# A change to a kernel

A Trainium2 kernel in Tile for eight cores. Each change is traced through the code before it is run; then its result is given, and at the end why.

## The inputs

From the reference program:

~~~python
D_MODEL = 2048
BATCH = 1
SEQ = 256
DEPTH = 1
SSM_EXPAND = 2
D_INNER = SSM_EXPAND * D_MODEL
SSM_HEAD_DIM = 64
SSM_HEADS = D_INNER // SSM_HEAD_DIM
SSM_GROUPS = 8
SSM_HEADS_PER_GROUP = SSM_HEADS // SSM_GROUPS
SSM_STATE = 128
SSM_CONV = 4
SSM_CHUNK = 256
D_XBC = D_INNER + 2 * SSM_GROUPS * SSM_STATE
ATTN_HEAD_DIM = 128
ATTN_HEADS = D_MODEL // ATTN_HEAD_DIM
D_ATTN = ATTN_HEADS * ATTN_HEAD_DIM
MOBA_BLOCK = 256
MOBA_TOPK = 3
MOBA_QCHUNK = 32
REL_BUCKETS = 32
REL_MAX_DIST = 128
D_FF = 5632
FFN_CONV = 3
EPS = 1e-6
IN_SPLITS = (D_INNER, D_XBC, SSM_HEADS, D_ATTN, D_ATTN, D_ATTN, 2 * D_MODEL)
D_IN_PROJ = sum(IN_SPLITS)
kernel_name = "hybrid_ssd_moba_convffn"
_drawn_inputs = setup_float32
def setup_float32(seed: int = 0) -> dict:
    key = jax.random.key(0)
    ks = jax.random.split(key, 24)
    f32 = jnp.float32
    def nrm(k, shape, scale):
        return jax.random.normal(k, shape, f32) * scale
    dt0 = jnp.exp(jax.random.uniform(ks[5], (DEPTH, SSM_HEADS), f32, math.log(1e-3), math.log(1e-1)))
    return {
        "x": nrm(ks[0], (BATCH, SEQ, D_MODEL), 1.0),
        "attn_norm_w": 1.0 + nrm(ks[1], (DEPTH, D_MODEL), 0.02),
        "w_in": nrm(ks[2], (DEPTH, D_MODEL, D_IN_PROJ), D_MODEL ** -0.5),
        "b_gate": nrm(ks[3], (DEPTH, 2 * D_MODEL), 0.02),
        "ssm_conv_w": nrm(ks[4], (DEPTH, SSM_CONV, D_XBC), SSM_CONV ** -0.5),
        "ssm_conv_b": nrm(ks[6], (DEPTH, D_XBC), 0.02),
        "ssm_dt_bias": dt0 + jnp.log(-jnp.expm1(-dt0)),
        "ssm_a_log": jnp.log(jax.random.uniform(ks[7], (DEPTH, SSM_HEADS), f32, 1.0, 16.0)),
        "ssm_d": 1.0 + nrm(ks[8], (DEPTH, SSM_HEADS), 0.1),
        "ssm_norm_w": 1.0 + nrm(ks[9], (DEPTH, D_INNER), 0.02),
        "q_norm_w": 1.0 + nrm(ks[10], (DEPTH, ATTN_HEAD_DIM), 0.02),
        "k_norm_w": 1.0 + nrm(ks[11], (DEPTH, ATTN_HEAD_DIM), 0.02),
        "rel_bias": nrm(ks[12], (REL_BUCKETS, ATTN_HEADS), 0.5),
        "w_ssm_out": nrm(ks[13], (DEPTH, D_INNER, D_MODEL), D_INNER ** -0.5),
        "w_attn_out": nrm(ks[14], (DEPTH, D_ATTN, D_MODEL), D_ATTN ** -0.5),
        "w_out": nrm(ks[15], (DEPTH, D_MODEL, D_MODEL), D_MODEL ** -0.5),
        "ffn_norm_w": 1.0 + nrm(ks[16], (DEPTH, D_MODEL), 0.02),
        "w_up": nrm(ks[17], (DEPTH, D_MODEL, 2 * D_FF), D_MODEL ** -0.5),
        "ffn_conv_w": nrm(ks[18], (DEPTH, FFN_CONV, 2 * D_FF), FFN_CONV ** -0.5),
        "ffn_conv_b": nrm(ks[19], (DEPTH, 2 * D_FF), 0.02),
        "w_down": nrm(ks[20], (DEPTH, D_FF, D_MODEL), D_FF ** -0.5),
    }
def setup_float32(seed=0):
    import zlib
    import numpy as np
    out = dict(_drawn_inputs(seed))
    spreads = {}
    factors = {'attn_norm_w': 3.18,
     'b_gate': 8.0,
     'ssm_conv_b': 3.889,
     'ssm_norm_w': 5.463,
     'q_norm_w': 8.0,
     'k_norm_w': 8.0,
     'ffn_norm_w': 4.356,
     'ffn_conv_b': 4.303,
     'ssm_d': 42.442}
    for name, (base, spread) in spreads.items():
        noise = np.random.default_rng([zlib.crc32(name.encode()), seed]).standard_normal(out[name].shape)
        drawn = base * np.exp(spread * noise) if base else spread * noise
        out[name] = __import__('jax').numpy.asarray(drawn.astype(out[name].dtype))
    for name, factor in factors.items():
        out[name] = (out[name] * factor).astype(out[name].dtype)
    return out
def setup_inputs():
    return {k: jnp.asarray(v).astype(jnp.bfloat16) for k, v in setup_float32(0).items()}
~~~

## The kernel

This version passes the check below. Parts that the changes do not touch are left out, as marked.

~~~python
import math
import ml_dtypes
import numpy as np
import concourse.bass as bass
from concourse import mybir
AX = ("core_a", "core_b", "hbm")
F32 = mybir.dt.float32
BF = mybir.dt.bfloat16
ACT = mybir.ActivationFunctionType
ALU = mybir.AluOpType
D = 2048
S = 256
KT = 16
NEG = -1e30
EPS = 1e-6
OFF_Z, OFF_X = 0, 4096
OFF_B, OFF_C = 8192, 9216
# ... lines 18 to 41 left out
def _consts():
# ... lines 43 to 48 left out
    sel = np.zeros((128, 8, 128), np.float32)
# ... lines 50 to 52 left out
    oh = np.zeros((128, 384), np.float32)
# ... lines 54 to 66 left out
def kernel(tc, ins, outs):
    nc = tc.nc
    V, A, P, T, SY = nc.vector, nc.scalar, nc.gpsimd, nc.tensor, nc.sync
# ... lines 70 to 72 left out
    d_big = nc.inline_tensor(c_big, name="c_big")
    d_f = nc.inline_tensor(c_f, name="c_f")
    ps_ = SY.partition_id()
    pp_ = P.partition_id()
    def cols(w, off, n, stride):
        return w[0][:, bass.ds(ps_ * stride + off, n)].rearrange("(k p) n -> p k n", p=128)
    from contextlib import ExitStack
    with ExitStack() as root:
        root.enter_context(tc.manual_schedule(engines={mybir.EngineType.PE, mybir.EngineType.Activation, mybir.EngineType.DVE, mybir.EngineType.Pool}))
        const = root.enter_context(tc.tile_pool(name="const", bufs=1))
        wts = root.enter_context(tc.tile_pool(name="wts", bufs=1))
        exch = root.enter_context(tc.tile_pool(name="exch", bufs=1))
        keep = root.enter_context(tc.tile_pool(name="keep", bufs=1))
        dram = root.enter_context(tc.tile_pool(name="dram", bufs=1, space=bass.MemoryType.DRAM))
        pmm = root.enter_context(tc.tile_pool(name="pmm", bufs=4, space=bass.MemoryType.PSUM))
        paux = root.enter_context(tc.tile_pool(name="paux", bufs=4, space=bass.MemoryType.PSUM))
        def mm_ps(name):
            return pmm.tile([128, 512], F32, tag="mm", name=name)
        def aux_ps(name, dt=F32):
            return paux.tile([128, 512 if dt == F32 else 1024], dt, tag="aux", name=name)
        ph1 = ExitStack()
        p1 = ph1.enter_context(tc.tile_pool(name="p1", bufs=1))
        p0 = ph1.enter_context(tc.tile_pool(name="p0", bufs=1))
        chain = []
        def after(inst, dep, why):
            tc.add_manual_dep(inst.ins, dep.ins.name, mybir.DependencyInfo(mybir.DependencyClass.Sync, mybir.DependencyReason.DATA), reason=why)
        def wdma(dst, src, depth=3):
            d = SY.dma_start(out=dst, in_=src)
            if len(chain) >= depth:
                after(d, chain[-depth], "bounded weight prefetch depth")
            chain.append(d)
            return d
        cbf = const.tile([128, 384], BF, name="cbf")
        A.dma_start(out=cbf[:], in_=d_bf[:, :])
        ident, ones, maskneg = cbf[:, 0:128], cbf[:, 128:256], cbf[:, 256:384]
        x = p0.tile([128, 2, D], BF, name="x", offset=0)
        xin = ins["x"][0].rearrange("(t p) n -> p t n", p=128)
        v1 = const.tile([16, 128], BF, name="v1")
        A.dma_start(out=v1[:], in_=ins["attn_norm_w"][0].rearrange("(k p) -> k p", p=128))
# ... lines 112 to 132 stand in the diff
        w_dt = const.tile([128, KT, 8], BF, name="w_dt")
        w_xs = wt(0, [128, KT, 512], "w_xs")
        w_b = wt(16384, [128, KT, 128], "w_b")
        w_c = wt(20480, [128, KT, 128], "w_c")
        w_z = wt(24576, [128, KT, 512], "w_z")
        w_q = wt(40960, [128, KT, 256], "w_q")
        w_k = wt(49152, [128, KT, 256], "w_k")
        w_v = wt(57344, [128, KT, 256], "w_v")
# ... lines 141 to 165 stand in the diff
        ssq = p1.tile([128, 2, 2], F32, name="ssq")
        rx = p1.tile([128, 2], F32, name="rx")
        junk = p0.tile([128, 2, 1024], BF, name="junk", offset=8192)
# ... lines 169 to 187 stand in the diff
        A.activation(junk[:, 0, :], x[:, 0, 1024:2048], ACT.Square, accum_out=ssq[:, 0, 1:2])
        A.activation(junk[:, 0, :], x[:, 1, 1024:2048], ACT.Square, accum_out=ssq[:, 1, 1:2])
# ... lines 190 to 227 stand in the diff
            V.tensor_scalar(rxl[:, t, :], ones_f, rx[:, t:t + 1], None, ALU.mult)
        e1s = exch.tile([128, 8, 4, S], BF, name="e1s", offset=0)
        e1a = exch.tile([128, 8, 2, S], BF, name="e1a", offset=16384)
        ctx1 = tc.collective(replica_groups=GROUPS, shared_outs=[e1s[:], e1a[:]], sems=2)
        cc = ctx1.__enter__()
        xsT = p1.tile([128, 4, S], BF, name="xsT")
        bcT = p1.tile([128, 2, S], BF, name="bcT")
        vav = const.tile([128, 40], F32, name="vav")
        cvw = lambda k, j: vav[:, 8 * k + j:8 * k + j + 1]
        cvb = lambda j: vav[:, 32 + j:33 + j]
        def proj(w, ps):
            for k in range(KT):
                T.matmul(ps, lhsT=w(k), rhs=hT[:, k, :], start=(k == 0), stop=(k == KT - 1))
        def conv_a(ps):
            u0 = p1.tile([128, S], F32, tag="u0", name="u0", bufs=4)
            V.tensor_tensor(u0[:], ps, rbx[:], ALU.mult)
            return u0
        def conv_b(j, u0):
            acc = p1.tile([128, S], F32, tag="acc", name="acc", bufs=3)
            A.activation(acc[:], u0[:], ACT.Identity, bias=cvb(j), scale=cvw(3, j))
            return acc
        def conv_c(j, u0, acc):
            for sh in (1, 2, 3):
                V.scalar_tensor_tensor(acc[:, sh:S], u0[:, 0:S - sh], cvw(3 - sh, j), acc[:, sh:S], ALU.mult, ALU.add)
        pxs = [mm_ps(f"ps_xs{j}") for j in range(4)]
        for q in range(4):
# ... lines 254 to 281 stand in the diff
        dtA = p1.tile([128, 2, 8], F32, name="dtA")
        aneg = p1.tile([128, 8], F32, name="aneg")
        for t in range(2):
            V.scalar_tensor_tensor(dtr[:, t, :], pdt[:, 8 * t:8 * t + 8], rx[:, t:t + 1], dtb[:, 0, :], ALU.mult, ALU.add)
        V.scalar_tensor_tensor(dte[:], dtr[:], -1.0, dtr[:], ALU.mult, ALU.min)
# ... lines 287 to 330 stand in the diff
            for t in range(2):
                T.transpose(psp[:, 128 * t:128 * t + 128], spl[:, t, :], ident)
            V.tensor_copy(splT[:], psp[:, 0:S])
        def small_x(t):
            pxx = aux_ps(f"ps_X{t}", BF)
            for j in range(4):
                T.transpose(pxx[:, j * 128:(j + 1) * 128], xsT[:, j, t * 128:(t + 1) * 128], ident)
            for j in range(4):
                dst = xpad[:, t, j, :].rearrange("p (q e) -> p q e", q=4)[:, 0::3, :]
                src = pxx[:, j * 128:(j + 1) * 128].rearrange("p (q e) -> p q e", q=2)
                V.tensor_tensor(dst, src, dt[:, t, 2 * j:2 * j + 2].unsqueeze(2).to_broadcast([128, 2, 64]), ALU.mult)
        cbt = p1.tile([128, 384], BF, name="cbt")
        def small_cb():
            pcb = aux_ps("ps_cb")
            T.matmul(pcb[:, 0:256], lhsT=bcT[:, 0, 0:128], rhs=bcT[:, 1, :], start=True, stop=True)
            T.matmul(pcb[:, 256:384], lhsT=bcT[:, 0, 128:256], rhs=bcT[:, 1, 128:256], start=True, stop=True)
            V.tensor_copy(cbt[:], pcb[:, 0:384])
# ... lines 348 to 355 left out
        def small_tz():
            for h in range(2):
                V.tensor_copy(tabb[:, h, :], tab[:, h:h + 1].to_broadcast([128, 128]))
            for h in range(2):
                ptz = aux_ps(f"ps_tz{h}")
                T.matmul(ptz[:, 0:384], lhsT=tabb[:, h, :], rhs=oh, start=True, stop=True)
                V.tensor_copy(tz[:, h, :], ptz[:, 0:384])
            for h in range(2):
                P.dma_start(out=tzd[h].rearrange("(p n) -> p n", p=128), in_=tz[:, h, :])
            for h in range(2):
                P.dma_start(out=bt[:, h, :], in_=tzd[h, 127:127 + 128 * 383].rearrange("(p r) -> p r", r=383)[:, 0:256])
        def small_vc():
            pvc = aux_ps("ps_vc", BF)
            T.transpose(pvc[:, 0:4], vc[0:4, :], ident[0:4, 0:4])
            V.tensor_copy(nrw[:, 0:4], pvc[:, 0:4])
            V.tensor_copy(dcf[:], dcol[:])
            V.tensor_scalar(wbc[:, 0, :], qkb[:, 0, :], 128.0 ** -0.5, None, ALU.mult)
            V.tensor_copy(wbc[:, 1, :], qkb[:, 1, :])
        ex = p0.tile([128, 8, 384], BF, name="ex", offset=0)
        mx = p0.tile([128, 8, 384], BF, name="mx", offset=10240)
        def decay(h):
            pa = aux_ps(f"ps_al{h}")
            T.matmul(pa[:, 0:256], lhsT=sel[:, h * 128:(h + 1) * 128], rhs=splT[:], start=True, stop=False)
            T.matmul(pa[:, 0:128], lhsT=ident, rhs=maskneg, start=False, stop=True)
            T.matmul(pa[:, 256:384], lhsT=sel[:, h * 128:(h + 1) * 128], rhs=splT[:, 128:256], start=True, stop=False)
# ... lines 381 to 387 stand in the diff
        V.tensor_tensor(rx2[:], rx[:], rx[:], ALU.mult)
        V.tensor_scalar(rx2[:], rx2[:], 1.0 / 128, None, ALU.mult)
        qn = [p1.tile([128, 4, 128], F32, name=f"qn{t}") for t in range(2)]
        qhl = [p1.tile([128, 2, 4, 128], BF, name=f"qhl{t}") for t in range(2)]
        qkT = p1.tile([128, 2, 4, S], BF, name="qkT")
        vtok = p1.tile([128, 2, 256], BF, name="vtok")
        pqk = [None, None]
        def tokproj(t, w, ps):
            for k in range(KT):
                T.matmul(ps, lhsT=hT[:, k, t * 128:(t + 1) * 128], rhs=w[:, k, :], start=(k == 0), stop=(k == KT - 1))
        def qk_sq(t, h):
            A.activation(sqj[:], pqk[t][:, h * 128:(h + 1) * 128], ACT.Square, accum_out=qs[:, t, h:h + 1])
        def qk_norm(t):
            V.tensor_scalar(qs[:, t, :], qs[:, t, :], rx2[:, t:t + 1], EPS, ALU.mult, ALU.add)
            rsqrt(qs[:, t, :], qs[:, t, :], 4)
            V.tensor_scalar(qs[:, t, :], qs[:, t, :], rx[:, t:t + 1], None, ALU.mult)
            for h in range(4):
                V.scalar_tensor_tensor(qn[t][:, h, :], pqk[t][:, h * 128:(h + 1) * 128], qs[:, t, h:h + 1], wbc[:, h // 2, :], ALU.mult, ALU.mult)
            A.activation(qhl[t][:, 0], qn[t][:], ACT.Copy)
            V.tensor_tensor(qhl[t][:, 1], qn[t][:], qhl[t][:, 0], ALU.subtract)
# ... lines 408 to 417 left out
        def ssm_y(j):
            py = aux_ps(f"ps_y{j}")
            for q in range(2):
                h = 2 * j + q
                T.matmul(py[:, 0:256], lhsT=xpad[:, 0, j, q * 128:(q + 1) * 128], rhs=mx[:, h, 0:256], start=(q == 0), stop=False)
                T.matmul(py[:, 128:256], lhsT=xpad[:, 1, j, q * 128:(q + 1) * 128], rhs=mx[:, h, 256:384], start=False, stop=(q == 1))
            V.scalar_tensor_tensor(yz[:, j, :], xsT[:, j, :], dcf[:, j:j + 1], py[:, 0:256], ALU.mult, ALU.add)
            V.tensor_tensor(yz[:, j, :], yz[:, j, :], sz[:, j, :], ALU.mult)
            A.activation(ysq[:, j, :], yz[:, j, :], ACT.Square)
        sz = p1.tile([128, 4, S], BF, name="sz")
        pz = [mm_ps(f"ps_z{j}") for j in range(4)]
        def z_quarter(q):
            for j in range(4):
# ... lines 431 to 468 stand in the diff
                T.matmul(pyn[:, t:t + 1], lhsT=ysq[:, j, t * 128:(t + 1) * 128], rhs=ones[:, 0:1], start=(j == 0), stop=(j == 3))
# ... lines 470 to 491 stand in the diff
        for t in range(2):
            A.activation(vtok[:, t, :], pv[:, 256 * t:256 * t + 256], ACT.Copy, scale=rx[:, t:t + 1])
        gate = keep.tile([128, 2, 2, S], BF, name="gate")
        hbg = const.tile([128, 4], F32, name="hbg")
        fnc = const.tile([128, 2], F32, name="fnc")
        fnw = lambda j: fnc[:, j:j + 1]
        def small_vg():
            pvg = aux_ps("ps_vg", BF)
            T.transpose(pvg[:, 0:6], vg[:], ident[0:6, 0:6])
            V.tensor_scalar(hbg[:], pvg[:, 0:4], 0.5, None, ALU.mult)
            V.tensor_copy(fnc[:], pvg[:, 4:6])
        def gate_mm(b, m):
            ps = mm_ps(f"ps_g{b}{m}")
# ... lines 505 to 507 left out
            gr = p1.tile([128, S], F32, tag="u0", name="gr", bufs=4)
# ... lines 509 to 581 left out
        fcw = lambda k, j: vbv[:, 16 * k + j:16 * k + j + 1]
# ... lines 583 to 591 left out
        w_d0 = wt(63744, [128, 6, 6, 256], "w_d0")
        w_u0 = wt(82176, [128, 5, 1408], "w_u0")
        w_d1 = wt(0, [128, 2, 6, 256], "w_d1")
        kpn = lambda w: w[0].rearrange("(k p) n -> p k n", p=128)
        for q in range(4):
            wdma(w_so[:, 8 * q:8 * q + 8, :], kpn(ins["w_ssm_out"])[:, 8 * q:8 * q + 8, :])
        for q in range(2):
            wdma(w_ao[:, 8 * q:8 * q + 8, :], kpn(ins["w_attn_out"])[:, 8 * q:8 * q + 8, :])
        for q in range(2):
            wdma(w_o[:, 8 * q:8 * q + 8, :], kpn(ins["w_out"])[:, 8 * q:8 * q + 8, :])
        w_up = ins["w_up"]
        for (dst, k0, kn) in ((w_u0, 0, 3), (w_u0, 3, 2), (w_u1, 5, 3), (w_u1, 8, 3), (w_u1, 11, 3), (w_u1, 14, 2)):
            kb = 0 if dst is w_u0 else 5
            d = dst[:, k0 - kb:k0 - kb + kn, :]
            src = lambda off, n: w_up[0][:, bass.ds(ps_ * 704 + off, n)].rearrange("(k p) n -> p k n", p=128)[:, k0:k0 + kn, :]
            wdma(d[:, :, 0:704], src(0, 704))
# ... lines 608 to 617 stand in the diff
        e3 = [p2.tile([128, 8, 2, HV], BF, name=f"e3{i}") for i in range(2)]
        e3s = p2.tile([128, 8, 4], BF, name="e3s")
        ctx2 = tc.collective(replica_groups=GROUPS, shared_outs=[e2[0][:], e2[1][:], e3[0][:], e3[1][:], e3s[:]], sems=5)
        cc = ctx2.__enter__()
        ypay = [p2.tile([128, 2, HV], BF, name=f"ypay{i}") for i in range(2)]
        hpay = [p2.tile([128, 2, HV], BF, name=f"hpay{i}") for i in range(2)]
        spay = p2.tile([128, 4], BF, name="spay")
        x1 = keep.tile([128, 2, S], F32, name="x1")
        HB = "R p m f -> S p R m f"
        for hf in range(2):
            ts_ = slice(hf * HV, hf * HV + HV)
            pop = [mm_ps(f"ps_op{hf}{m}") for m in range(2)]
# ... lines 630 to 633 left out
            for m in range(2):
                for k in range(16):
                    T.matmul(pop[m][:, 128:256], lhsT=w_ao[:, k, m * 128:(m + 1) * 128], rhs=e1a[:, k // 2, k % 2, ts_], start=(k == 0), stop=(k == 15))
                t1 = p2.tile([128, HV], F32, tag="t1", name="t1", bufs=2)
                t2 = p2.tile([128, HV], F32, tag="t2", name="t2", bufs=2)
                V.tensor_tensor(t1[:], pop[m][:, 0:128], gate[:, 0, m, ts_], ALU.mult)
                V.tensor_tensor(t2[:], pop[m][:, 128:256], gate[:, 1, m, ts_], ALU.mult)
                V.tensor_tensor(ypay[hf][:, m, :], t1[:], t2[:], ALU.add)
            inc = cc.remote_dma_broadcast_einops(e2[hf][:], ypay[hf][:], remote_sem=cc.sems[hf], repeat=HB)
            cc.wait_inc(cc.sems[hf], inc, acquire=[e2[hf][:]])
        sqx = p2.tile([128, 2, S], BF, name="sqx")
        for hf in range(2):
            ts_ = slice(hf * HV, hf * HV + HV)
            for m in range(2):
                ps = mm_ps(f"ps_wo{hf}{m}")
# ... lines 649 to 658 stand in the diff
        for i in range(2):
            P.memset(apay[i][0][64:128, 0, :], 0.0)
        pb = p2.tile([128, 11, S + 2], F32, name="pb")
        P.memset(pb[:, :, 0:2], 0.0)
        rb = p2.tile([128, S], F32, name="rb")
# ... lines 664 to 666 left out
        def up_mm(hf, i):
            j = JO[i]
            ps = mm_ps(f"ps_u{hf}_{j}") if i % 2 == 0 else aux_ps(f"ps_u{hf}_{j}")
            for k in range(KT):
                lw = w_u0[:, k, j * 128:(j + 1) * 128] if k < 5 else w_u1[:, k - 5, j * 128:(j + 1) * 128]
                T.matmul(ps[:, 0:HV], lhsT=lw, rhs=e3[hf][:, k // 2, k % 2, :], start=(k == 0), stop=(k == KT - 1))
            return ps
        def up_post(hf, i, ps):
            j = JO[i]
            o = 2 + hf * HV
# ... lines 677 to 688 stand in the diff
                sg[j] = g
            elif j > 5:
                pc, sl = PIECE[j - 6]
                P.tensor_tensor(apay[hf][pc][:, sl, :], sg[j - 6][:], ua[:], ALU.mult)
                if j in (7, 10):
                    send_act(hf, pc)
            else:
                g = p2.tile([128, HV], F32, tag="sg", name="sg", bufs=4)
                A.activation(g[0:64, :], ua[0:64, :], ACT.Silu)
                up = p2.tile([128, HV], F32, tag="up5", name="up5", bufs=2)
                A.activation(up[0:64, :], ua[64:128, :], ACT.Copy)
                V.tensor_tensor(apay[hf][0][0:64, 0, :], g[0:64, :], up[0:64, :], ALU.mult)
        pend = []
        pend2 = []
        def drain(n_keep):
# ... lines 704 to 710 stand in the diff
            if i == 0:
                pq = aux_ps("ps_sx")
                for hf in range(2):
                    for m in range(2):
                        T.matmul(pq[:, hf:hf + 1], lhsT=sqx[:, m, hf * HV:hf * HV + HV], rhs=ones[:, 0:1], start=(m == 0), stop=(m == 1))
                V.tensor_copy(spay[:, 0:2], pq[:, 0:2])
                V.tensor_tensor(spay[:, 2:4], pq[:, 0:2], spay[:, 0:2], ALU.subtract)
# ... lines 718 to 722 left out
        ssx = p2.tile([128, 2], F32, name="ssx")
# ... lines 724 to 727 left out
        for t in range(2):
            V.tensor_scalar(rbl[:, t, :], ones_f, ssx[:, t:t + 1], None, ALU.mult)
        prb = aux_ps("ps_rb")
        for t in range(2):
            T.matmul(prb[:, t * 128:(t + 1) * 128], lhsT=rbl[:, t, :], rhs=ident_f, start=True, stop=True)
        A.activation(rb[:], prb[:, 0:S], ACT.Copy)
        def send_act(hf, pc):
            inc = cc.remote_dma_broadcast_einops(e4[hf][pc][:], apay[hf][pc][:], remote_sem=cc.sems[2 * hf + pc], repeat=HB)
            cc.wait_inc(cc.sems[2 * hf + pc], inc, acquire=[e4[hf][pc][:]])
        for i in range(6, 11):
            pend.append((0, i, up_mm(0, i)))
            drain(4)
        for i in range(11):
# ... lines 741 to 747 stand in the diff
            for m in range(2):
                T.matmul(po[:, m * 128:(m + 1) * 128], lhsT=x1[:, m, ts_], rhs=ident_f, start=(m == 0), stop=False)
            for pc in range(2):
                for r in range(8):
                    wd = w_d0[:, r] if r < 6 else w_d1[:, r - 6]
                    for j in range(6):
                        if PIECE[j][0] == pc:
                            n = 128 if j < 5 else 64
                            T.matmul(po[:, 0:256], lhsT=e4[hf][pc][0:n, r, PIECE[j][1], :], rhs=wd[0:n, j, :], start=False, stop=(pc == 1 and r == 7 and j == 4))
            ob = p2.tile([128, 256], BF, tag="ob", name="ob", bufs=2)
            A.activation(ob[:], po[:, 0:256], ACT.Copy)
            inc = cc.remote_dma_broadcast_einops(e5[hf][:], ob[:], remote_sem=cc.sems[4 + hf], repeat="R p f -> S p R f")
            cc.wait_inc(cc.sems[4 + hf], inc, acquire=[e5[hf][:]])
            SY.dma_start(out=out[0, ts_, :], in_=e5[hf][:].rearrange("p r f -> p (r f)"))
        ctx3.__exit__(None, None, None)
~~~

## The check

Each version is built for the chip and then run in the instruction-level simulator with its race detector on. The run must end, and the outputs must be finite and agree with the reference within bounds. A version can fail by a data race, a semaphore race, a deadlock, NaN or inf, wrong values, a read of memory that it has not written, or a refusal by the build. The simulator fills memory that was never written with NaN and refuses most reads of bytes that still belong to an earlier tile. Tile gives a tile its slot at its first write; tiles of one tag take their slots in the order in which the code first writes them, while other ready work may be reordered; a deadlock over slots is found when the kernel is built. The race detector takes semaphore waits and drains, with what follows from them, as order. Queue order serves between TensorE's matmuls and transposes, except in the row-tile case below; on another engine it does not order a compute instruction's write after an earlier compute instruction's read, whatever the distance. It also counts as data races, when nothing orders them, two engines on one PSUM bank and 32-partition quadrant, reads included; two matmuls from different row tiles of one tiling mode into one bank and quadrant; and two Pool instructions in which different Q7 cores both read or both write the same 16 partitions, the cores being counted from each operand's start partition. A wait on an engine's compute instruction covers its earlier compute instructions. Most reads of SBUF or PSUM bytes last written under another tensor's name are refused, padding included.

## Change 1, to the kernel above

~~~diff
--- before.py
+++ after.py
@@ -112,21 +112,61 @@
         for hf in range(2):
             for t in range(2):
                 SY.dma_start(out=x[:, t, hf * 1024:(hf + 1) * 1024], in_=xin[:, t, hf * 1024:(hf + 1) * 1024])
+        cf = const.tile([128, 384], F32, name="cf")
+        A.dma_start(out=cf[:], in_=d_f[:, :])
+        ident_f, triu_f, ones_f = cf[:, 0:128], cf[:, 128:256], cf[:, 256:384]
         va = const.tile([6, 5, 128], BF, name="va")
+        dtb = const.tile([128, 2, 8], BF, name="dtb")
         cw = ins["ssm_conv_w"][0]
         cb_ = ins["ssm_conv_b"][0]
-        P.dma_start(out=va[0:4, 0:4, :], in_=cw[:, bass.ds(pp_ * 512, 512)].rearrange("k (j p) -> j k p", p=128))
-        P.dma_start(out=va[4:5, 0:4, :], in_=cw[:, bass.ds(pp_ * 128 + 4096, 128)].rearrange("k (j p) -> j k p", p=128))
-        P.dma_start(out=va[5:6, 0:4, :], in_=cw[:, bass.ds(pp_ * 128 + 5120, 128)].rearrange("k (j p) -> j k p", p=128))
-        P.dma_start(out=va[0:4, 4, :], in_=cb_[bass.ds(pp_ * 512, 512)].rearrange("(j p) -> j p", p=128))
-        P.dma_start(out=va[4:5, 4, :], in_=cb_[bass.ds(pp_ * 128 + 4096, 128)].rearrange("(j p) -> j p", p=128))
-        P.dma_start(out=va[5:6, 4, :], in_=cb_[bass.ds(pp_ * 128 + 5120, 128)].rearrange("(j p) -> j p", p=128))
-        cf = const.tile([128, 384], F32, name="cf")
-        P.dma_start(out=cf[:], in_=d_f[:, :])
-        ident_f, triu_f, ones_f = cf[:, 0:128], cf[:, 128:256], cf[:, 256:384]
-        dtb = const.tile([128, 2, 8], BF, name="dtb")
-        P.dma_start(out=dtb[:, 0, :], in_=ins["ssm_dt_bias"][0].partition_broadcast(128))
-        P.dma_start(out=dtb[:, 1, :], in_=ins["ssm_a_log"][0].partition_broadcast(128))
+        vc = const.tile([8, 128], BF, name="vc")
+        qkb = const.tile([128, 2, 128], BF, name="qkb")
+        tab = const.tile([128, 2], BF, name="tab")
+        cbig = const.tile([128, 1408], BF, name="cbig")
+        dcol = const.tile([128, 4], BF, name="dcol")
+        sel, oh = cbig[:, 0:1024], cbig[:, 1024:1408]
+        vg = const.tile([6, 128], BF, name="vg")
+        xsl = p1.tile([128, 2, 256], BF, name="xsl")
+        vb = const.tile([11, 4, 128], BF, name="vb")
+        bg = ins["b_gate"][0]
+        fw = ins["ffn_conv_w"][0]
+        fb = ins["ffn_conv_b"][0]
+        P.memset(tab[:], 0.0)
+        P.memset(tab[32:64, :], NEG)
+        dsk = ins["ssm_d"][0].rearrange("(j q) -> q j", q=2)
+        smalls_ = [
+            (va[0:4, 0:4, :], cw[:, bass.ds(ps_ * 512, 512)].rearrange("k (j p) -> j k p", p=128)),
+            (va[4:5, 0:4, :], cw[:, bass.ds(ps_ * 128 + 4096, 128)].rearrange("k (j p) -> j k p", p=128)),
+            (va[5:6, 0:4, :], cw[:, bass.ds(ps_ * 128 + 5120, 128)].rearrange("k (j p) -> j k p", p=128)),
+            (va[0:4, 4, :], cb_[bass.ds(ps_ * 512, 512)].rearrange("(j p) -> j p", p=128)),
+            (va[4:5, 4, :], cb_[bass.ds(ps_ * 128 + 4096, 128)].rearrange("(j p) -> j p", p=128)),
+            (va[5:6, 4, :], cb_[bass.ds(ps_ * 128 + 5120, 128)].rearrange("(j p) -> j p", p=128)),
+            (dtb[:, 0, :], ins["ssm_dt_bias"][0].partition_broadcast(128)),
+            (dtb[:, 1, :], ins["ssm_a_log"][0].partition_broadcast(128)),
+            (cbig[:], d_big[:, :]),
+            (tab[0:32, :], ins["rel_bias"][:, :]),
+            (dcol[0:64, :], dsk[0].partition_broadcast(64)),
+            (dcol[64:128, :], dsk[1].partition_broadcast(64)),
+            (vc[0:4, :], ins["ssm_norm_w"][0].rearrange("(j p) -> j p", p=128)),
+            (qkb[:, 0, :], ins["q_norm_w"][0].partition_broadcast(128)),
+            (qkb[:, 1, :], ins["k_norm_w"][0].partition_broadcast(128)),
+            (vg[0:2, :], bg[bass.ds(ps_ * 256, 256)].rearrange("(j p) -> j p", p=128)),
+            (vg[2:4, :], bg[bass.ds(ps_ * 256 + 2048, 256)].rearrange("(j p) -> j p", p=128)),
+            (vg[4:6, :], ins["ffn_norm_w"][0].rearrange("(j p) -> j p", p=128)),
+            (xsl[:], ins["x"][0][:, bass.ds(ps_ * 256, 256)].rearrange("(t p) n -> p t n", p=128)),
+        ]
+        for gi, (base, row) in enumerate(((0, 0), (5632, 6))):
+            smalls_ += [
+                (vb[row:row + 5, 0:3, :], fw[:, bass.ds(ps_ * 704 + base, 640)].rearrange("k (j p) -> j k p", p=128)),
+                (vb[row:row + 5, 3, :], fb[bass.ds(ps_ * 704 + base, 640)].rearrange("(j p) -> j p", p=128)),
+                (vb[5:6, 0:3, 64 * gi:64 * gi + 64], fw[:, bass.ds(ps_ * 704 + base + 640, 64)].rearrange("k (j p) -> j k p", p=64)),
+                (vb[5:6, 3, 64 * gi:64 * gi + 64], fb[bass.ds(ps_ * 704 + base + 640, 64)].rearrange("(j p) -> j p", p=64)),
+            ]
+        def sdma(n):
+            with nc.allow_non_contiguous_dma(reason="few tiny vectors"):
+                for _ in range(min(n, len(smalls_))):
+                    d, sr = smalls_.pop(0)
+                    SY.dma_start(out=d, in_=sr)
         w_in = ins["w_in"]
         def wt(off, shape, name, dt=BF):
             return wts.tile(shape, dt, name=name, offset=off)
@@ -141,25 +181,30 @@
         w_g = wt(65536, [128, 2, KT, 256], "w_g")
         for q in range(4):
             wdma(w_xs[:, 4 * q:4 * q + 4, :], cols(w_in, OFF_X, 512, 512)[:, 4 * q:4 * q + 4, :])
+            sdma(2)
         wdma(w_dt[:], cols(w_in, OFF_DT, 8, 8))
-        wdma(w_b[:], cols(w_in, OFF_B, 128, 128))
-        wdma(w_c[:], cols(w_in, OFF_C, 128, 128))
         for q in range(4):
             wdma(w_z[:, 4 * q:4 * q + 4, :], cols(w_in, OFF_Z, 512, 512)[:, 4 * q:4 * q + 4, :])
+            sdma(1)
+        wdma(w_b[:], cols(w_in, OFF_B, 128, 128))
+        sdma(2)
+        wdma(w_c[:], cols(w_in, OFF_C, 128, 128))
         for w_, off in ((w_q, OFF_Q), (w_k, OFF_K), (w_v, OFF_V)):
             for q in range(2):
                 wdma(w_[:, 8 * q:8 * q + 8, :], cols(w_in, off, 256, 256)[:, 8 * q:8 * q + 8, :])
+                sdma(2)
         for b in range(2):
             for q in range(2):
                 wdma(w_g[:, b, 8 * q:8 * q + 8, :], cols(w_in, OFF_G + 2048 * b, 256, 256)[:, 8 * q:8 * q + 8, :])
+                sdma(2)
         xpad = p1.tile([128, 2, 4, 256], BF, name="xpad")
-        V.memset(xpad[:], 0.0)
+        P.memset(xpad[:], 0.0)
         onec = const.tile([128, 1], F32, name="onec")
         V.memset(onec[:], 1.0)
         mhalf = const.tile([128, 1], F32, name="mhalf")
         V.memset(mhalf[:], -0.5)
         spl = p1.tile([128, 2, 128], BF, name="spl")
-        V.memset(spl[:], 0.0)
+        P.memset(spl[:], 0.0)
         def rsqrt(dst, src, n):
             P.tensor_tensor(dst, src, mhalf[:].to_broadcast([128, n]), ALU.pow)
         anw = const.tile([128, 16], F32, name="anw")
@@ -169,19 +214,19 @@
         hT = p1.tile([128, KT, S], BF, name="hT")
         A.activation(junk[:, 0, :], x[:, 0, 0:1024], ACT.Square, accum_out=ssq[:, 0, 0:1])
         V.scalar_tensor_tensor(junk[:, 1, :], x[:, 1, 0:1024], 1.0, x[:, 1, 0:1024], ALU.mult, ALU.mult, accum_out=ssq[:, 1, 0:1])
-        for g in range(4):
-            pt = mm_ps(f"ps_xT{g}").bitcast(BF) if False else aux_ps(f"ps_xT{g}", BF)
-            pt = pt.rearrange("p (k n) -> p k n", k=4)
+        for g in range(8):
+            pt = pmm.tile([128, 1024], BF, tag="mm", name=f"ps_xT{g}") if g % 2 == 0 else aux_ps(f"ps_xT{g}", BF)
+            pt = pt[:, 0:512].rearrange("p (k n) -> p k n", k=2)
             for t in range(2):
-                for j in range(4):
-                    T.transpose(pt[:, j, t * 128:(t + 1) * 128], x[:, t, (4 * g + j) * 128:(4 * g + j + 1) * 128], ident)
+                for j in range(2):
+                    T.transpose(pt[:, j, t * 128:(t + 1) * 128], x[:, t, (2 * g + j) * 128:(2 * g + j + 1) * 128], ident)
             if g == 0:
-                ps1 = pmm.tile([128, 1024], BF, tag="mm", name="ps_v1")
+                ps1 = aux_ps("ps_v1", BF)
                 T.transpose(ps1[:, 0:16], v1[:], ident[0:16, 0:16])
                 V.tensor_copy(anw[:], ps1[:, 0:16])
-            for j in range(4):
-                k = 4 * g + j
-                if j in (1, 3) and not (g == 3 and j == 3):
+            for j in range(2):
+                k = 2 * g + j
+                if g % 2 == 1 and g != 7:
                     A.activation(hT[:, k, :], pt[:, j, :], ACT.Copy, scale=anw[:, k:k + 1])
                 else:
                     V.tensor_scalar(hT[:, k, :], pt[:, j, :], anw[:, k:k + 1], None, ALU.mult)
@@ -190,38 +235,6 @@
         V.tensor_tensor(rx[:].unsqueeze(2), ssq[:, :, 0:1], ssq[:, :, 1:2], ALU.add)
         V.tensor_scalar(rx[:], rx[:], 1.0 / D, EPS, ALU.mult, ALU.add)
         rsqrt(rx[:], rx[:], 2)
-        vc = const.tile([8, 128], BF, name="vc")
-        qkb = const.tile([128, 2, 128], BF, name="qkb")
-        tab = const.tile([128, 2], BF, name="tab")
-        V.memset(tab[:], 0.0)
-        V.memset(tab[32:64, :], NEG)
-        cbig = const.tile([128, 1408], BF, name="cbig")
-        dcol = const.tile([128, 4], BF, name="dcol")
-        with nc.allow_non_contiguous_dma(reason="few tiny vectors"):
-            P.dma_start(out=tab[0:32, :], in_=ins["rel_bias"][:, :])
-            P.dma_start(out=cbig[:], in_=d_big[:, :])
-            dsk = ins["ssm_d"][0].rearrange("(j q) -> q j", q=2)
-            for q in range(2):
-                P.dma_start(out=dcol[64 * q:64 * q + 64, :], in_=dsk[q].partition_broadcast(64))
-        sel, oh = cbig[:, 0:1024], cbig[:, 1024:1408]
-        P.dma_start(out=qkb[:, 0, :], in_=ins["q_norm_w"][0].partition_broadcast(128))
-        P.dma_start(out=qkb[:, 1, :], in_=ins["k_norm_w"][0].partition_broadcast(128))
-        P.dma_start(out=vc[0:4, :], in_=ins["ssm_norm_w"][0].rearrange("(j p) -> j p", p=128))
-        bg = ins["b_gate"][0]
-        vg = const.tile([6, 128], BF, name="vg")
-        P.dma_start(out=vg[0:2, :], in_=bg[bass.ds(pp_ * 256, 256)].rearrange("(j p) -> j p", p=128))
-        P.dma_start(out=vg[2:4, :], in_=bg[bass.ds(pp_ * 256 + 2048, 256)].rearrange("(j p) -> j p", p=128))
-        P.dma_start(out=vg[4:6, :], in_=ins["ffn_norm_w"][0].rearrange("(j p) -> j p", p=128))
-        xsl = p1.tile([128, 2, 256], BF, name="xsl")
-        P.dma_start(out=xsl[:], in_=ins["x"][0][:, bass.ds(pp_ * 256, 256)].rearrange("(t p) n -> p t n", p=128))
-        vb = const.tile([11, 4, 128], BF, name="vb")
-        fw = ins["ffn_conv_w"][0]
-        fb = ins["ffn_conv_b"][0]
-        for gi, (base, row) in enumerate(((0, 0), (5632, 6))):
-            P.dma_start(out=vb[row:row + 5, 0:3, :], in_=fw[:, bass.ds(pp_ * 704 + base, 640)].rearrange("k (j p) -> j k p", p=128))
-            P.dma_start(out=vb[row:row + 5, 3, :], in_=fb[bass.ds(pp_ * 704 + base, 640)].rearrange("(j p) -> j p", p=128))
-            P.dma_start(out=vb[5:6, 0:3, 64 * gi:64 * gi + 64], in_=fw[:, bass.ds(pp_ * 704 + base + 640, 64)].rearrange("k (j p) -> j k p", p=64))
-            P.dma_start(out=vb[5:6, 3, 64 * gi:64 * gi + 64], in_=fb[bass.ds(pp_ * 704 + base + 640, 64)].rearrange("(j p) -> j p", p=64))
         rbx = p1.tile([128, S], F32, name="rbx")
         rxl = p1.tile([128, 2, 128], F32, name="rxl")
         for t in range(2):
@@ -254,28 +267,28 @@
             for j in range(4):
                 for k in range(4 * q, 4 * q + 4):
                     T.matmul(pxs[j][:, 0:S], lhsT=w_xs[:, k, j * 128:(j + 1) * 128], rhs=hT[:, k, :], start=(k == 0), stop=(k == KT - 1))
-            if q == 2:
-                prx = aux_ps("ps_rx")
-                for t in range(2):
-                    T.matmul(prx[:, t * 128:(t + 1) * 128], lhsT=rxl[:, t, :], rhs=ident_f, start=True, stop=True)
-                V.tensor_copy(rbx[:], prx[:, 0:S])
-                pva = aux_ps("ps_va", BF)
-                for k in range(5):
-                    T.transpose(pva[:, 8 * k:8 * k + 6], va[:, k, :], ident[0:6, 0:6])
-                V.tensor_copy(vav[:].rearrange("p (k j) -> p k j", k=5)[:, :, 0:6], pva[:, 0:40].rearrange("p (k j) -> p k j", k=5)[:, :, 0:6])
+        prx = aux_ps("ps_rx")
+        for t in range(2):
+            T.matmul(prx[:, t * 128:(t + 1) * 128], lhsT=rxl[:, t, :], rhs=ident_f, start=True, stop=True)
+        V.tensor_copy(rbx[:], prx[:, 0:S])
+        pva = aux_ps("ps_va", BF)
+        for k in range(5):
+            T.transpose(pva[:, 8 * k:8 * k + 6], va[:, k, :], ident[0:6, 0:6])
+        V.tensor_copy(vav[:].rearrange("p (k j) -> p k j", k=5)[:, :, 0:6], pva[:, 0:40].rearrange("p (k j) -> p k j", k=5)[:, :, 0:6])
         pdt = aux_ps("ps_dt")
         for t in range(2):
             for k in range(KT):
                 T.matmul(pdt[:, 8 * t:8 * t + 8], lhsT=hT[:, k, t * 128:(t + 1) * 128], rhs=w_dt[:, k, :], start=(k == 0), stop=(k == KT - 1))
+        def conv_pair(js, us, accs):
+            for sh in (1, 2, 3):
+                for j, u0, acc in zip(js, us, accs):
+                    V.scalar_tensor_tensor(acc[:, sh:S], u0[:, 0:S - sh], cvw(3 - sh, j), acc[:, sh:S], ALU.mult, ALU.add)
         u = [None] * 6
         ac = [None] * 6
-        u[0] = conv_a(pxs[0][:, 0:S])
-        ac[0] = conv_b(0, u[0])
-        u[1] = conv_a(pxs[1][:, 0:S])
-        ac[1] = conv_b(1, u[1])
-        conv_c(0, u[0], ac[0])
-        u[2] = conv_a(pxs[2][:, 0:S])
-        ac[2] = conv_b(2, u[2])
+        for j in range(4):
+            u[j] = conv_a(pxs[j][:, 0:S])
+            ac[j] = conv_b(j, u[j])
+        conv_pair((0, 1), u[0:2], ac[0:2])
         dtr = p1.tile([128, 2, 8], F32, name="dtr")
         dt = p1.tile([128, 2, 8], F32, name="dt")
         dte = p1.tile([128, 2, 8], F32, name="dte")
@@ -287,44 +300,27 @@
         A.activation(aneg[:], dtb[:, 1, :], ACT.Exp)
         A.activation(dte[:], dte[:], ACT.Exp)
         A.activation(dte[:], dte[:], ACT.Ln, bias=onec[:])
-        conv_c(1, u[1], ac[1])
+        conv_pair((2, 3), u[2:4], ac[2:4])
         V.scalar_tensor_tensor(dt[:], dtr[:], 0.0, dte[:], ALU.max, ALU.add)
         for t in range(2):
             V.scalar_tensor_tensor(dtA[:, t, :], dt[:, t, :], -1.0, aneg[:], ALU.mult, ALU.mult)
-        A.activation(xsT[:, 0, :], ac[0][:], ACT.Silu)
-        u[3] = conv_a(pxs[3][:, 0:S])
-        ac[3] = conv_b(3, u[3])
-        A.activation(xsT[:, 1, :], ac[1][:], ACT.Silu)
-        conv_c(2, u[2], ac[2])
-        A.activation(xsT[:, 2, :], ac[2][:], ACT.Silu)
-        conv_c(3, u[3], ac[3])
-        A.activation(xsT[:, 3, :], ac[3][:], ACT.Silu)
-        pb_ = mm_ps("ps_b")
-        proj(lambda k: w_b[:, k, :], pb_[:, 0:S])
-        u[4] = conv_a(pb_[:, 0:S])
-        ac[4] = conv_b(4, u[4])
-        pac = aux_ps("ps_acs")
-        T.matmul(pac[:, 0:8], lhsT=triu_f, rhs=dtA[:, 0, :], start=True, stop=True)
-        T.matmul(pac[:, 8:16], lhsT=ones_f, rhs=dtA[:, 0, :], start=True, stop=False)
-        T.matmul(pac[:, 8:16], lhsT=triu_f, rhs=dtA[:, 1, :], start=False, stop=True)
-        conv_c(4, u[4], ac[4])
-        A.activation(bcT[:, 0, :], ac[4][:], ACT.Silu)
-        pc_ = mm_ps("ps_c")
-        proj(lambda k: w_c[:, k, :], pc_[:, 0:S])
+        for j in range(4):
+            A.activation(xsT[:, j, :], ac[j][:], ACT.Silu)
         acs = p1.tile([128, 2, 8], F32, name="acs")
         nacs = p1.tile([128, 2, 8], F32, name="nacs")
-        V.tensor_copy(acs[:], pac[:, 0:16].rearrange("p (t h) -> p t h", t=2))
-        V.tensor_scalar(nacs[:], acs[:], -1.0, None, ALU.mult)
         res = p1.tile([128, 2, 8], F32, name="res")
-        V.tensor_copy(spl[:, :, 0:8], acs[:])
-        V.tensor_tensor(res[:], acs[:], spl[:, :, 0:8], ALU.subtract)
-        V.tensor_copy(spl[:, :, 8:16], res[:])
-        V.tensor_tensor(res[:], res[:], spl[:, :, 8:16], ALU.subtract)
-        V.tensor_copy(spl[:, :, 16:24], res[:])
-        u[5] = conv_a(pc_[:, 0:S])
-        ac[5] = conv_b(5, u[5])
-        conv_c(5, u[5], ac[5])
-        A.activation(bcT[:, 1, :], ac[5][:], ACT.Silu)
+        def small_acs():
+            pac = aux_ps("ps_acs")
+            T.matmul(pac[:, 0:8], lhsT=triu_f, rhs=dtA[:, 0, :], start=True, stop=True)
+            T.matmul(pac[:, 8:16], lhsT=ones_f, rhs=dtA[:, 0, :], start=True, stop=False)
+            T.matmul(pac[:, 8:16], lhsT=triu_f, rhs=dtA[:, 1, :], start=False, stop=True)
+            V.tensor_copy(acs[:], pac[:, 0:16].rearrange("p (t h) -> p t h", t=2))
+            V.tensor_copy(spl[:, :, 0:8], acs[:])
+            V.tensor_scalar(nacs[:], acs[:], -1.0, None, ALU.mult)
+            V.tensor_tensor(res[:], acs[:], spl[:, :, 0:8], ALU.subtract)
+            V.tensor_copy(spl[:, :, 8:16], res[:])
+            V.tensor_tensor(res[:], res[:], spl[:, :, 8:16], ALU.subtract)
+            V.tensor_copy(spl[:, :, 16:24], res[:])
         splT = p1.tile([128, S], BF, name="splT")
         def small_spl():
             psp = aux_ps("ps_spl", BF)
@@ -381,7 +377,9 @@
             T.matmul(pa[:, 256:384], lhsT=ident, rhs=maskneg, start=False, stop=True)
             A.activation(ex[:, h, 0:256], pa[:, 0:256], ACT.Exp, bias=nacs[:, 0, h:h + 1])
             A.activation(ex[:, h, 256:384], pa[:, 256:384], ACT.Exp, bias=nacs[:, 1, h:h + 1])
-            V.tensor_tensor(mx[:, h, :], ex[:, h, :], cbt[:], ALU.mult)
+        def decay_m(h):
+            eng = V if h % 2 == 0 else P
+            eng.tensor_tensor(mx[:, h, :], ex[:, h, :], cbt[:], ALU.mult)
         qs = p1.tile([128, 2, 4], F32, name="qs")
         sqj = p1.tile([128, 128], BF, name="sqj")
         rx2 = p1.tile([128, 2], F32, name="rx2")
@@ -431,38 +429,56 @@
                 for k in range(4 * q, 4 * q + 4):
                     T.matmul(pz[j][:, 0:S], lhsT=w_z[:, k, j * 128:(j + 1) * 128], rhs=hT[:, k, :], start=(k == 0), stop=(k == KT - 1))
         z_quarter(0)
+        small_acs()
+        z_quarter(1)
         small_spl()
-        z_quarter(1)
         small_x(0)
         z_quarter(2)
-        small_cb()
         decay(0)
         decay(1)
         small_x(1)
-        small_vc()
         z_quarter(3)
-        for h in range(2, 6):
-            decay(h)
+        decay(2)
+        decay(3)
         zrs = []
         for j in range(4):
             zr = p1.tile([128, S], F32, tag="u0", name="zr", bufs=4)
             V.tensor_tensor(zr[:], pz[j][:, 0:S], rbx[:], ALU.mult)
             zrs.append(zr)
+        pb_ = mm_ps("ps_b")
+        proj(lambda k: w_b[:, k, :], pb_[:, 0:S])
+        for h in range(4, 8):
+            decay(h)
+        for j in range(4):
+            A.activation(sz[:, j, :], zrs[j][:], ACT.Silu)
+        u[4] = conv_a(pb_[:, 0:S])
+        ac[4] = conv_b(4, u[4])
+        small_tz()
+        conv_c(4, u[4], ac[4])
+        A.activation(bcT[:, 0, :], ac[4][:], ACT.Silu)
+        pc_ = mm_ps("ps_c")
+        proj(lambda k: w_c[:, k, :], pc_[:, 0:S])
+        small_vc()
+        u[5] = conv_a(pc_[:, 0:S])
+        ac[5] = conv_b(5, u[5])
+        conv_c(5, u[5], ac[5])
+        A.activation(bcT[:, 1, :], ac[5][:], ACT.Silu)
         pqk[0] = mm_ps("ps_qk0")
         tokproj(0, w_q, pqk[0][:, 0:256])
-        decay(6)
-        decay(7)
-        for j in range(4):
-            A.activation(sz[:, j, :], zrs[j][:], ACT.Silu)
-        ssm_y(0)
-        ssm_y(1)
         tokproj(0, w_k, pqk[0][:, 256:512])
-        ssm_y(2)
-        ssm_y(3)
+        small_cb()
+        for h in range(8):
+            decay_m(h)
         for h in range(4):
             qk_sq(0, h)
         pqk[1] = mm_ps("ps_qk1")
         tokproj(1, w_q, pqk[1][:, 0:256])
+        qk_norm(0)
+        for j in range(4):
+            ssm_y(j)
+        tokproj(1, w_k, pqk[1][:, 256:512])
+        for h in range(4):
+            qk_sq(1, h)
         pyn = aux_ps("ps_yn")
         for t in range(2):
             for j in range(4):
@@ -470,22 +486,17 @@
         ryc = p1.tile([128, 2], F32, name="ryc")
         V.tensor_scalar(ryc[:], pyn[:, 0:2], 1.0 / 512, EPS, ALU.mult, ALU.add)
         rsqrt(ryc[:], ryc[:], 2)
-        small_tz()
-        qk_norm(0)
         ryl = p1.tile([128, 2, 128], F32, name="ryl")
         for t in range(2):
             V.tensor_scalar(ryl[:, t, :], ones_f, ryc[:, t:t + 1], None, ALU.mult)
-        tokproj(1, w_k, pqk[1][:, 256:512])
+        pv = mm_ps("ps_v")
+        tokproj(0, w_v, pv[:, 0:256])
         pry = aux_ps("ps_ry")
         for t in range(2):
             T.matmul(pry[:, t * 128:(t + 1) * 128], lhsT=ryl[:, t, :], rhs=ident_f, start=True, stop=True)
         for j in range(4):
             V.scalar_tensor_tensor(yg[:, j, :], yz[:, j, :], nrmw(j), pry[:, 0:S], ALU.mult, ALU.mult)
         inc_s = cc.remote_dma_broadcast_einops(e1s[:], yg[:], remote_sem=cc.sems[0], repeat="R p m f -> S p R m f")
-        for h in range(4):
-            qk_sq(1, h)
-        pv = mm_ps("ps_v")
-        tokproj(0, w_v, pv[:, 0:256])
         qk_norm(1)
         qk_T(0)
         tokproj(1, w_v, pv[:, 256:512])
@@ -608,10 +619,6 @@
             wdma(d[:, :, 704:768], src(5632 + 640, 64))
             wdma(d[:, :, 768:1408], src(5632, 640))
         wdv = ins["w_down"][0].rearrange("(c r) n -> c r n", c=8)
-        for dst, c0, cn in ((w_d0, 0, 6), (w_d1, 6, 2)):
-            for c in range(cn):
-                wdma(dst[:, c, 0:5, :], wdv[c0 + c, 0:640, :].rearrange("(j p) n -> p j n", p=128))
-            wdma(dst[0:64, :, 5, :], wdv[c0:c0 + cn, 640:704, :].rearrange("c p n -> p c n"))
         p2 = root.enter_context(tc.tile_pool(name="p2", bufs=1, reuse_waits="tile"))
         HV = 128
         e2 = [p2.tile([128, 8, 2, HV], BF, name=f"e2{i}") for i in range(2)]
@@ -649,10 +656,16 @@
                 for k in range(16):
                     T.matmul(ps[:, 0:128], lhsT=w_o[:, k, m * 128:(m + 1) * 128], rhs=e2[hf][:, k // 2, k % 2, :], start=(k == 0), stop=(k == 15))
                 V.tensor_tensor(x1[:, m, ts_], ps[:, 0:128], xres[:, m, ts_], ALU.add)
-                V.tensor_scalar(hpay[hf][:, m, :], x1[:, m, ts_], fnw(m), None, ALU.mult)
+                last_h = V.tensor_scalar(hpay[hf][:, m, :], x1[:, m, ts_], fnw(m), None, ALU.mult)
                 A.activation(sqx[:, m, ts_], x1[:, m, ts_], ACT.Square)
             inc = cc.remote_dma_broadcast_einops(e3[hf][:], hpay[hf][:], remote_sem=cc.sems[2 + hf], repeat=HB)
             cc.wait_inc(cc.sems[2 + hf], inc, acquire=[e3[hf][:]])
+        for dst, c0, cn in ((w_d0, 0, 6), (w_d1, 6, 2)):
+            for c in range(cn):
+                d_ = wdma(dst[:, c, 0:5, :], wdv[c0 + c, 0:640, :].rearrange("(j p) n -> p j n", p=128))
+                if c0 + c == 0:
+                    after(d_, last_h, "keep the fabric free for the x1 exchange")
+            wdma(dst[0:64, :, 5, :], wdv[c0:c0 + cn, 640:704, :].rearrange("c p n -> p c n"))
         e4 = [[exch.tile([128, 8, 3, HV], BF, name=f"e4{i}{p}", offset=12288 * i + 6144 * p) for p in range(2)] for i in range(2)]
         e5 = [p2.tile([128, 8, 256], BF, name=f"e5{i}") for i in range(2)]
         apay = [[p2.tile([128, 3, HV], BF, name=f"apay{i}{p}") for p in range(2)] for i in range(2)]
@@ -677,12 +690,15 @@
             V.tensor_tensor(pb[:, j, o:o + HV], ps[:, 0:HV], rb[:, hf * HV:hf * HV + HV], ALU.mult)
             ua = p2.tile([128, HV], F32, tag="ua", name="ua", bufs=6)
             A.activation(ua[:], pb[:, j, o:o + HV], ACT.Identity, bias=fcb(j), scale=fcw(2, j))
-            return ua
+            ub = p2.tile([128, HV], F32, tag="ub", name="ub", bufs=4)
+            A.activation(ub[:], pb[:, j, o - 1:o - 1 + HV], ACT.Copy, scale=fcw(1, j))
+            return ua, ub
         def up_post2(hf, i, ua):
             j = JO[i]
             o = 2 + hf * HV
-            for sh in (1, 2):
-                V.scalar_tensor_tensor(ua[:], pb[:, j, o - sh:o - sh + HV], fcw(2 - sh, j), ua[:], ALU.mult, ALU.add)
+            ua, ub = ua
+            V.scalar_tensor_tensor(ua[:], pb[:, j, o - 2:o - 2 + HV], fcw(0, j), ua[:], ALU.mult, ALU.add)
+            P.tensor_tensor(ua[:], ua[:], ub[:], ALU.add)
             if j < 5:
                 g = p2.tile([128, HV], F32, tag="sg", name="sg", bufs=4)
                 A.activation(g[:], ua[:], ACT.Silu)
@@ -704,7 +720,7 @@
             while len(pend) > n_keep:
                 hf, i, ps = pend.pop(0)
                 pend2.append((hf, i, up_post(hf, i, ps)))
-                if len(pend2) > 1:
+                if len(pend2) > 2:
                     up_post2(*pend2.pop(0))
         for i in range(6):
             pend.append((0, i, up_mm(0, i)))
@@ -741,7 +757,8 @@
             pend.append((1, i, up_mm(1, i)))
             drain(max(1, 4 - i))
         drain(0)
-        up_post2(*pend2.pop(0))
+        while pend2:
+            up_post2(*pend2.pop(0))
         for hf in range(2):
             ts_ = slice(hf * HV, hf * HV + HV)
             po = mm_ps(f"ps_dn{hf}")
~~~

### Trace

1. The hunks, in order.
- Setup: the small loads leave the Pool queue for `smalls_`, issued on SP by `sdma(n)`; `cf` goes to the Activation queue; the `tab` memsets go to Pool.
- Weights: `sdma` calls are interleaved, `w_b`/`w_c` load after `w_z`; the `xpad` and `spl` memsets go to Pool.
- Transposes: 8 groups of 2 instead of 4 of 4, alternating tags `mm` and `aux`; `ps_v1` moves to `aux`.
- The old Pool load block is removed.
- `ps_rx` and `ps_va` move after the `pxs` loop; convs for j = 0..3 are regrouped (tags `u0`, `acc`), with a new `conv_pair`.
- The four Silus are grouped; the b and c projections move later; `small_acs` appears.
- `decay` loses its multiply, and `decay_m` alternates DVE and Pool.
- z, b, c, qk, y and v are reordered (tags `mm`, `aux`, `u0`, `acc`).
- `w_down` loads move behind `last_h`.
- FFN conv: new tag `ub` (4 buffers), Pool add, `pend2` depth 2, and a `while` at the end.

2. Small loads: does every entry get issued? `smalls_` starts with 19 entries and adds 2 × 4 = 8, giving 27. The calls take 4×2 = 8, then 4×1 (12), 2 (14), 6×2 (26), and then 1 of the 8 asked for in the gate loop. `min(n, len(smalls_))` stops at 27. All are issued, including `xsl` and `vb`. `tab[0:32, :]` is written by `P.memset(tab[:], 0.0)` and then by the SP DMA under the same tile name, so Tile sees the write after write. The offsets now use `ps_`, SP's own partition id, on SP's queue. This closes.

3. The memsets: `xpad`, `spl` and `tab` are SBUF, which Pool may write. `P.memset(tab[32:64, :], NEG)` follows `P.memset(tab[:], 0.0)`; partitions 32 to 63 belong to cores 2 and 3 for ordinary work. An operand starting at 32 is a pair of Pool writes to one tile, for which Tile generates the dependency. Closed.

4. Transposes: tag `mm` has 4 slots. `ps_xT0`, `2`, `4`, `6` take them, each `[128, 1024]` bf16 = 2048 bytes, one bank. The `aux` writes run `ps_v1`, `ps_xT1`, `3`, `5`, `7`; the fifth takes the slot of `ps_v1`, whose reader `V.tensor_copy(anw[:], ps1[:, 0:16])` comes earlier. The first write of `ps_xT0` precedes that of `ps_v1`, but they have different tags. `pxs[0..3]` then wait for the `hT` copies of groups 0, 2, 4 and 6, all earlier on DVE. Each k from 0 to 15 is written once, since k = 2g + j. No cycle.

5. The conv block. The tag sizes come from unchanged lines: `tag="u0", name="u0", bufs=4` in `conv_a`, and `tag="acc", name="acc", bufs=3` in `conv_b`. The new loop is `for j in range(4): u[j] = conv_a(...); ac[j] = conv_b(j, u[j])`.
- j = 0: DVE writes `u[0]` into u0 slot 0; ACT writes `ac[0]` into acc slot 0.
- j = 1: `u[1]` into u0 slot 1, `ac[1]` into acc slot 1.
- j = 2: `u[2]` into slot 2, `ac[2]` into acc slot 2, the last free one.
- j = 3: `u[3]` into u0 slot 3, which is free. `ac[3]` needs an acc slot, and three tiles are live.

6. Question: can a slot come free before `ac[3]` is written? A tile releases when all its accessors are done. For `ac[0]` these are the ACT write, three DVE instructions in `conv_pair((0, 1), u[0:2], ac[0:2])`, and `A.activation(xsT[:, j, :], ac[j][:], ACT.Silu)` with j = 0. The DVE part is reachable, since `conv_pair` for 0 and 1 needs neither `u[3]`'s reader nor `ac[3]`. The Silu is an ACT instruction. In code order on ACT it comes after `conv_b(3, u[3])`, after `A.activation(aneg[:], ...)`, and after the two `dte` activations. `ac[1]` and `ac[2]` are no better, because their Silus stand in that same later loop.

7. Question: can ACT run the Silu ahead of `conv_b(3)`? The kernel opens `tc.manual_schedule(engines={... EngineType.Activation, mybir.EngineType.DVE ...})`, which by its name and set puts ACT's order in the code's hands. The Trainium skill's PSUM page adds that ScalarE's queue is strict FIFO, so the chip does not rescue the order either. ACT then stands at the first write of `ac[3]`, waiting for a release that follows an instruction behind it on its own queue. That is a cycle of length one engine.

8. Test against the old order: the removed lines place `A.activation(xsT[:, 0, :], ac[0][:], ACT.Silu)` before `u[3] = conv_a(...)` and `ac[3] = conv_b(3, u[3])`. There at most three `acc` tiles are live at once, which agrees with `bufs=3`. The new order needs four, and no hunk touches the `conv_b` line. The suspicion stands: a slot deadlock.

9. Further on the same tags. The `zr` tiles take u0 slots 0 to 3, released by the two `conv_pair` calls. `u[4]` then takes `zr0`'s slot, whose Silu into `sz` is written just before `u[4]`. `ac[4]` and `ac[5]` come after the Silus of 0..3. No further cycle here.

10. PSUM tag `mm` after that: `pz0..3`, `ps_b`, `ps_c`, `ps_qk0`, `ps_qk1`, `ps_v`. `ps_b` takes `pz0`'s slot, whose reader `V.tensor_tensor(zr[:], pz[j][:, 0:S], ...)` is earlier in code. `ps_v` takes `ps_b`'s slot, read by `conv_a` earlier. Closed.

11. `decay_m`: Pool reads `ex` and `cbt` and writes `mx`, all SBUF tiles. `cbt` is written in `small_cb()` immediately before the loop, `ex` in `decay(0)` to `decay(7)`, all earlier. `ssm_y` reads `mx` later. `wbc` for `qk_norm(0)` comes from `small_vc()`, also earlier. `small_spl()` follows `small_acs()`, and `decay` follows `small_spl()`. These are closed by the call order.

12. FFN conv: `up_post` writes `ua` and `ub`. `pend2` reaches 3 entries before `up_post2` pops one, so 3 `ub` are live against 4 slots. `ua` has 6 slots, with 3 live plus the one being multiplied. `P.tensor_tensor(ua[:], ua[:], ub[:], ALU.add)` is SBUF only. The read `pb[:, j, o - 1:o - 1 + HV]` at hf = 0 starts at column 1, covered by `P.memset(pb[:, :, 0:2], 0.0)`. The closing `while pend2` empties what is left. Closed.

13. `w_down`: the first load waits on `last_h`, a DVE instruction already traced above it. That instruction needs `w_o`, issued earlier on SP, and the first exchange. No loop through SP shows in the printed lines.

14. Weighing. The only fault found is in steps 5 to 8: four live `acc` tiles with three slots, and the releasing Silu behind the blocked write on ACT. It depends on no timing. Because Tile hands out slots at first writes, the build should find it before any simulation. The remaining doubt is whether manual scheduling could let ACT take the Silu first. The forecast is a deadlock over slots at the first write of `ac[3]`.

Verdict before the run: it deadlocks (chance of passing: 5 in 100).

### Result

The version deadlocked.

~~~text
concourse.bass_interp.DeadlockException: Deadlock detected!
Tile acc_423 (needed by I-424, InstActivation from kernel.py::260) is waiting for a slot of tag 'acc' (without tag= or offset=, a tile's tag is its name) of pool 'p1' (bufs=3); all of that tag's slots are held by acc_411, acc_415, acc_419.
Tile w_ao_1105 (needed by I-1115, InstDMACopy from kernel.py::100) is waiting for a slot of tag 'offset=16384 bytes=8192 bufs=1 align_bytes=32' of pool 'wts' (bufs=1); live tiles on the bytes of that tag's free slots: w_b_151, w_c_152.
Tile w_o_1106 (needed by I-1117, InstDMACopy from kernel.py::100) is waiting for a slot of tag 'offset=24576 bytes=8192 bufs=1 align_bytes=32' of pool 'wts' (bufs=1); live tiles on the bytes of that tag's free slots: w_z_153.
If the tiles on a line above must be live at the same time, raise bufs= for their tag or give some of them another tag.
If tiles on the same bytes must be live at the same time, give one of them other bytes, for example with offset= or a larger ring window.
Core 0, ins I-439, InstActivation from kernel.py::300 deadlocked waiting for instruction I-424, InstActivation from kernel.py::260 to start in instruction I-439
Core 0, ins I-440, InstActivation from kernel.py::301 deadlocked waiting for instruction I-439, InstActivation from kernel.py::300 to start in instruction I-440
Core 0, ins I-441, InstActivation from kernel.py::302 deadlocked waiting for instruction I-440, InstActivation from kernel.py::301 to complete in instruction I-441
Core 0, ins I-443, InstTensorScalarPtr from kernel.py::285 deadlocked waiting for instruction I-424, InstActivation from kernel.py::260 to complete in instruction I-443
Core 0, ins I-444, InstTensorScalarPtr from kernel.py::285 deadlocked waiting for instruction I-443, InstTensorScalarPtr from kernel.py::285 to start in instruction I-444
[cut]
~~~

## Trying a fix

Steps 5 to 8 found this fault. The message's acc_423, needed by I-424 at line 260 in `conv_b`, is `ac[3]`; acc_411, acc_415 and acc_419 are `ac[0]` to `ac[2]`. The `w_ao` and `w_o` lines follow from the stalled b, c and z projections. Moving one Silu needs no more SBUF than `bufs=3`.

~~~diff
--- before.py
+++ after.py
@@ -288,5 +288,6 @@
         for j in range(4):
             u[j] = conv_a(pxs[j][:, 0:S])
-            ac[j] = conv_b(j, u[j])
+            if j < 3:
+                ac[j] = conv_b(j, u[j])
         conv_pair((0, 1), u[0:2], ac[0:2])
         dtr = p1.tile([128, 2, 8], F32, name="dtr")
@@ -301,9 +302,11 @@
         A.activation(dte[:], dte[:], ACT.Exp)
         A.activation(dte[:], dte[:], ACT.Ln, bias=onec[:])
+        A.activation(xsT[:, 0, :], ac[0][:], ACT.Silu)
+        ac[3] = conv_b(3, u[3])
         conv_pair((2, 3), u[2:4], ac[2:4])
         V.scalar_tensor_tensor(dt[:], dtr[:], 0.0, dte[:], ALU.max, ALU.add)
         for t in range(2):
             V.scalar_tensor_tensor(dtA[:, t, :], dt[:, t, :], -1.0, aneg[:], ALU.mult, ALU.mult)
-        for j in range(4):
+        for j in range(1, 4):
             A.activation(xsT[:, j, :], ac[j][:], ACT.Silu)
         acs = p1.tile([128, 2, 8], F32, name="acs")
~~~

The Silu of `ac[0]` now stands before `ac[3]` on the Activation queue and needs only the first `conv_pair`, so at most three `acc` tiles are live. DVE waits for `ac[3]` only at the second pair, after the `dtr` work that the exponentials need. No buffer is added. Hidden risks are the 2048 bytes of `ub`, the two overlapping Pool memsets of `tab`, and left-out lines; the slot order itself looks sound. Chance of passing: 77 in 100.

The patched version passed the check.

The run confirms that three `acc` slots now suffice and that no second fault shows in the check; the patched version was not run on a chip. The patch cures the fault. It gives up part of the regrouping: `conv_b(3, u[3])` now stands between the first Silu and the other three, and behind the exponentials on Activation, so the second `conv_pair` waits for them. The two `tab` memsets also passed, though no run tested them alone.

## Why change 1 failed

The rule is Tile's slot rule, given with the check: a tile of a full tag waits at its first write for a release. If the release lies behind that write on an engine held to code order, the wait has no end. Before the change, `bufs=3` was enough because the Silu of `ac[0]` preceded `conv_b(3, u[3])`.

On a chip. The build stops while the instructions are being ordered, so no program exists and nothing reaches a chip.

The trace in hindsight. The forecast was right. Steps 5 to 8 decided it.

Step 3 is false in "partitions 32 to 63 belong to cores 2 and 3". Counted from the operand's start, `tab[32:64, :]` is written by cores 0 and 1; in the full `tab[:]` memset cores 2 and 3 write those partitions. The two memsets therefore cross cores and need an order. The patched version keeps both memsets and passes.

Step 7 read the fixed Activation order from the name `manual_schedule`, a guess. The message settles it: the Activation instructions at the `aneg` and `dte` lines wait in code order behind the blocked write, which closes the doubt left in step 14. Step 13 rested on printed lines only; the patched version keeps that code and passes.

To carry over. When a change regroups a loop so that tiles of one tag are all written before their last readers run, count the live tiles against `bufs` and check whether the releasing reader sits behind the blocked write, either on the same manually ordered engine or through what another engine waits for.
